# A change to a kernel

A Trainium2 kernel in raw Bass. Each change is traced through the code before it is run; then its result is given, and at the end why.

## The inputs

From the reference program:

~~~python
D_MODEL = 1024
BATCH = 1
SEQ = 512
DEPTH = 2
HEAD_DIM = 64
N_RET = 6
N_NSA = 6
N_KV = 2
HPG = N_NSA // N_KV
N_GM = 4
GM_DIM = 64
RET_W = N_RET * HEAD_DIM
NSA_W = N_NSA * HEAD_DIM
GM_W = N_GM * GM_DIM
MIX_W = RET_W + NSA_W + GM_W
RET_CHUNK = 128
CMP_LEN = 32
CMP_STRIDE = 16
SEL_BLOCK = 64
N_SEL = 16
WINDOW = 512
Q_BLOCK = 128
GM_CHUNK = 128
N_BUCKETS = 32
MAX_DISTANCE = 128
ROPE_THETA = 10000.0
D_FF = -(-8 * D_MODEL // (3 * 256)) * 256
SPLIT_SIZES = (RET_W, RET_W, RET_W, RET_W, NSA_W, 3 * 2 * N_KV * HEAD_DIM, 3 * N_NSA, 2 * GM_W)
IN_W = sum(SPLIT_SIZES)
EPS = 1e-6
BIG = 1e9
NEG = -1e30
GRID_W = 64
CTX_LEN = 256
N_MIXERS = 2
N_DN_LAYERS = (DEPTH + N_MIXERS - 1) // N_MIXERS
N_DA_LAYERS = DEPTH // N_MIXERS
DN_HEADS = 8
DN_DK = 128
DN_DV = 128
DN_CONV = 5
DN_CHUNK = 64
DA_HEADS = 8
DA_DIM = 64
DA_QBLOCK = 128
ROPE_BASE = 10000.0
FFN_HIDDEN = -(-(8 * D_MODEL) // (3 * 256)) * 256
DEEPNORM_ALPHA = (2.0 * DEPTH) ** 0.25
LN_EPS = 1e-5
def setup_inputs(seed=0):
    out = dict(first_inputs(seed))
    for name, value in second_inputs(seed + 1).items():
        if name != "x":
            out[name + "_2"] = value
    return out
def setup_inputs(seed=0):
    import zlib
    import numpy as np
    out = dict(_drawn_inputs(seed))
    spreads = {}
    factors = {'nsa_q_gain': 8.0,
     'nsa_k_gain': 8.0,
     'gm_b': 6.254,
     'ffn_norm': 2.891,
     'ada_b_2': 6.155,
     'dn_norm_g_2': 31.318,
     'da_lambda_2': 4.493,
     'da_subln_g_2': 30.404,
     'rel_bias': 2.91}
    for name, (base, spread) in spreads.items():
        noise = np.random.default_rng([zlib.crc32(name.encode()), seed]).standard_normal(out[name].shape)
        drawn = base * np.exp(spread * noise) if base else spread * noise
        out[name] = jnp.asarray(drawn.astype(out[name].dtype))
    for name, factor in factors.items():
        out[name] = (out[name] * factor).astype(out[name].dtype)
    return out
~~~

## The kernel

This version passes the check below. Parts that the changes do not touch are left out, as marked.

~~~python
import math
import numpy as np
import concourse.bass as bass
from concourse import mybir
from concourse.alu_op_type import AluOpType as ALU
F32 = mybir.dt.float32
F32R = mybir.dt.float32r
ACT = mybir.ActivationFunctionType
AX = mybir.AxisListType
P = 128
EPS = 1e-6
D = 1024
KT = D // P
# ... lines 14 to 16 left out
NT2 = (SEQ + CTX) // P
# ... lines 18 to 37 left out
HALF = 4
# ... lines 39 to 44 left out
N_SM = _at
# ... lines 46 to 53 left out
    out, at = {}, 0
# ... lines 55 to 58 left out
C2, N_C2 = table(("tri", 256), ("gmask", 256), ("imask", 256), ("b16", 64), ("corner16", 64), ("eye", 64), ("zero_eye", 64), ("norm_g", 128),
                  ("ln", 48))
DN, N_DN = table(("conv", 60), ("alog", 8), ("dt", 8))
N_WAB = 2 * 16
C3, N_C3 = table(("subln_column", 1))
C0 = {"ident": (0, 128), "ones": (128, 128)}
# ... lines 65 to 70 left out
class Arena:
    def __init__(self, tensor, start, end):
        self.tensor, self.at, self.end = tensor, start, end
    def take(self, *shape):
        n = int(np.prod(shape))
        start, self.at = self.at, self.at + n
        assert self.at <= self.end, (self.at, self.end)
        v = self.tensor[:, start:start + n]
        if len(shape) == 2:
            v = v.rearrange("p (a b) -> p a b", b=shape[1])
        elif len(shape) == 3:
            v = v.rearrange("p (a b c) -> p a b c", b=shape[1], c=shape[2])
        return v
class Chained:
    def __init__(self, eng, sem):
        self.eng, self.sem, self.n = eng, sem, 0
    def link(self, instruction):
        self.n += 1
        instruction.then_inc(self.sem, 1)
        self.eng.wait_ge(self.sem, self.n)
def cols(table, tile, name, *shape):
    at, n = table[name]
    v = tile[:, at:at + n]
    if len(shape) == 2:
        v = v.rearrange("p (a b) -> p a b", b=shape[1])
    return v
class Semaphores:
    def __init__(self, nc):
        sem = nc.alloc_semaphore
# ... lines 100 to 127 left out
        self.pt_ps = sem("pt_ps")
        self.o_ps = sem("o_ps")
        self.combined_pool = sem("combined_pool")
        self.heads_copied = sem("heads_copied")
        self.mods_loaded = sem("mods_loaded")
        self.ov_ps = sem("ov_ps")
        self.ab_ps = sem("ab_ps")
        self.mods_ready = sem("mods_ready")
# ... lines 136 to 141 stand in the diff
        self.exps_ready = sem("exps_ready")
        self.pt_ready = sem("pt_ready")
        self.lam_exps_ready = sem("lam_exps_ready")
        self.lam_loaded = sem("lam_loaded")
        self.log_decay_ready = sem("log_decay_ready")
        self.qkv_silu = sem("qkv_silu")
        self.lam_sums_ready = sem("lam_sums_ready")
        self.nstd_ready = sem("nstd_ready")
# ... lines 150 to 259 left out
def build(nc, T):
# ... lines 261 to 264 left out
    S = Semaphores(nc)
    k.S = S
# ... lines 267 to 278 left out
    with nc.sbuf_tensor("arena", [P, ARENA], F32) as arena:
        pass
    hidden_operands = place("hidden_operands", ARENA, F32R)
    k.arena_operands = hidden_operands
    k.psum = nc.alloc_psum_tensor("psum", [P, 8, 512], F32)
    k.ps = k.psum[:, :, :]
    k.ring, k.ring_lo, k.hi = [[v[:, PIECE * i:PIECE * (i + 1)] for i in range(n)]
                               for v, n in ((pieces_in, RING), (pieces_lo, RING), (pieces_hi, 2))]
    k.x = Arena(x_mem, 0, NT2 * D).take(NT2, D)
    k.xt_operands = xt_operands
    xr = Arena(xt_operands, 0, 2 * KT * NT2 * P)
    k.xTh, k.xTl = xr.take(KT, NT2 * P), xr.take(KT, NT2 * P)
    k.value = lambda v: bass.AP(xt_mem, v.offset, v.ap)
    k.hs = Arena(hidden_operands, 0, 4 * SEQ).take(4, SEQ).rearrange("p (a b) c -> p a b c", b=2)
    tiles = Arena(xt_operands, 0, 2 * KT * SEQ).take(16, SEQ)
    k.hs_ring = [(k.hs[:, i, 0], k.hs[:, i, 1]) for i in range(2)] + [(tiles[:, 2 * i], tiles[:, 2 * i + 1]) for i in range(8)]
    k.hs_short = Arena(hidden_operands, 0, 4 * SEQ).take(8, 2 * P).rearrange("p (a b) c -> p a b c", b=2)
    common = Arena(arena, ARENA - N_C0 - 256, ARENA)
    arena_end = common.at
    k.c0 = common.take(N_C0)
    k.ident = cols(C0, k.c0, "ident")
    k.ones = cols(C0, k.c0, "ones")
    k.small = common.take(256)
    k.x1 = k.x[:, 0:NT1, :]
    xr = Arena(xt_operands, 0, 2 * KT * SEQ)
    k.x1h, k.x1l = xr.take(KT, SEQ), xr.take(KT, SEQ)
    k.mix = Arena(xt_mem, xr.at, xr.at + NT1 * D).take(NT1, D)
    k.back_x = x_mem[:, NT1 * D:NT2 * D]
    k.back_xt = xt_mem[:, 0:2 * KT * SEQ]
    lasting = Arena(arena, arena_end - N_C1 - N_SM - N_NSA * (512 + NT1 * 32) - NT1 * 18 - 8, arena_end)
    work_end = lasting.at
    k.c1 = lasting.take(N_C1)
    k.sm = lasting.take(N_SM)
    k.bias = lasting.take(N_NSA, 512)
    k.biasc = lasting.take(N_NSA, NT1, 32)
    k.gates = lasting.take(NT1, 18)
    k.gains = lasting.take(8)
    a = Arena(arena, 0, work_end)
# ... lines 317 to 319 left out
    b = Arena(arena, 4 * SEQ, work_end)
    k.hid = b.take(FT, SEQ)
    k.silu = b.take(2, SEQ)
    k.hn = Arena(arena, 0, work_end).take(NT1, D)
# ... lines 324 to 335 left out
    k.st = lambda h, j: bt[:, 1280 * (h % 4) + (0, 512, 896, 1152)[j]:1280 * (h % 4) + (512, 896, 1152, 1280)[j]]
# ... lines 337 to 346 left out
    ada = Arena(xt_mem, 2 * KT * SEQ, 2 * KT * SEQ + NT1 * D)
# ... lines 348 to 436 left out
def take_split(k, pe, slot, n):
    pe.wait_ge(k.S.lo_ready, n + QUARTERS if n else 1)
    return k.hi[n % 2], k.ring_lo[slot[0] % RING]
# ... lines 440 to 450 left out
def spin_pe(k, pe, moving, bank, n):
    for _ in range(n):
        signal_later(k, pe.matmul(k.ps[:, bank, :], k.ident, moving, start=True, stop=True))
# ... lines 454 to 458 left out
def split_dve(k, e, n, with_lo=True):
    dve, S = e.eng, k.S
# ... lines 461 to 466 left out
    e.link(dve.tensor_copy(k.hi[n % 2], k.ring[i]))
# ... lines 468 to 470 left out
class FirstPiece:
# ... lines 472 to 478 left out
    def copy(self, q):
        k, e = self.k, self.e
        e.eng.tensor_copy(self.part(k.hi[0], q), self.part(k.ring[self.i], q)).then_inc(e.sem, 1)
        e.n += 1
    def quarter(self):
# ... lines 484 to 492 left out
        e.eng.tensor_tensor(self.part(k.ring_lo[self.i], q), self.part(k.ring[self.i], q),
                            self.part(k.hi[0], q).bitcast(F32), ALU.subtract).then_inc(k.S.lo_ready, 1)
# ... lines 495 to 498 left out
def split_lo_dve(k, e, n, i):
    e.eng.tensor_tensor(k.ring_lo[i], k.ring[i], k.hi[n % 2].bitcast(F32), ALU.subtract).then_inc(k.S.lo_ready, 1)
# ... lines 501 to 503 left out
    act, S, T = e.eng, k.S, k.T
# ... lines 505 to 524 left out
    dve, S = e.eng, k.S
# ... lines 526 to 532 left out
    S = k.S
# ... lines 534 to 538 left out
    S = k.S
# ... lines 540 to 543 left out
    S = k.S
# ... lines 545 to 547 left out
    S = k.S
# ... lines 549 to 554 left out
def flips_pe(k, pe, h):
    S = k.S
# ... lines 557 to 561 left out
    flip = cols(C1, k.c1, "flip")
    for i, (at, n) in enumerate(((0, 512), (512, 384))):
        last = pe.matmul(k.ps[:, flip_bank(h) + i, 0:n], flip, k.hankel[:, h, at:at + n], start=True, stop=True)
    last.then_inc(S.flip_ps, 1)
def flips_dve(k, dve, h):
    S = k.S
# ... lines 568 to 572 left out
        at = 415 - P * i
        ins = dve.tensor_copy(k.biasc[:, h, i, 0:N_CMP], flipped[:, at:at + 16 * (N_CMP - 1) + 1:16])
    ins.then_inc(S.flip_taken, 1)
class Turn:
# ... lines 577 to 582 left out
    def each(self):
        return [(n, kt, t0, slice(t0 * P, (t0 + m) * P)) for n, (kt, t0, m) in enumerate(self.jobs)]
class TurnPe:
# ... lines 586 to 588 left out
    def upto(self, count):
        ahead = len(self.turn.banks)
        while self.n < min(count, len(self.turn.jobs)):
# ... lines 592 to 598 left out
            for t in range(m):
                last = self.pe.transpose(self.turn.bank(self.k, self.n)[:, t * P:(t + 1) * P],
                                         self.src[:, t0 + t, kt * P:(kt + 1) * P], self.k.ident)
# ... lines 602 to 609 left out
    act, S = e.eng, k.S
# ... lines 611 to 616 left out
def turn_scaled_dve(k, e, dst, turn, scale=None, halfway=None, before={}):
    dve, S = e.eng, k.S
    for n, kt, t0, span in turn.each():
# ... lines 620 to 623 left out
        hi, lo = dst[0][:, kt, span].bitcast(F32), dst[1][:, kt, span]
        dve.wait_ge(S.x_hi_ready, n + 1)
        if scale:
            ins = dve.scalar_tensor_tensor(lo, turn.bank(k, n), scale(kt), hi, ALU.mult, ALU.subtract)
        else:
            ins = dve.tensor_tensor(lo, turn.bank(k, n), hi, ALU.subtract)
        ins.then_inc(S.x_lo_ready, 1)
def turn_shifted_act(k, e, dst, turn, scale, shift, before={}):
    act, S = e.eng, k.S
# ... lines 633 to 638 left out
def turn_shifted_dve(k, e, dst, turn, before={}):
    dve, S = e.eng, k.S
    def rest(n):
        _, kt, t0, span = turn.each()[n]
        lo = dst[1][:, kt, span]
        dve.wait_ge(S.x_hi_ready, n + 1)
        dve.tensor_tensor(lo, k.value(lo), dst[0][:, kt, span].bitcast(F32), ALU.subtract).then_inc(S.x_lo_ready, 1)
# ... lines 646 to 656 left out
    act, S = e.eng, k.S
# ... lines 658 to 667 left out
    dve, S = e.eng, k.S
# ... lines 669 to 675 left out
    act, S = e.eng, k.S
# ... lines 677 to 682 left out
def rms_dve(k, e, name, turn, before={}):
    dve, S = e.eng, k.S
# ... lines 685 to 689 left out
    pe, S = e.eng, k.S
# ... lines 691 to 726 left out
        at = NG_AT + 2 * NG * kt
        for part, x in enumerate((k.x1h, k.x1l)):
# ... lines 729 to 736 left out
        last = pe.transpose(k.ps[:, 5, 2 * NG * t:2 * NG * (t + 1)], k.tmp[0:2 * NG, t * P:(t + 1) * P],
                            k.ident[0:2 * NG, 0:2 * NG])
# ... lines 739 to 742 left out
    act, S = e.eng, k.S
# ... lines 744 to 762 left out
def in_t_dve(k, e, _):
    dve, S = e.eng, k.S
# ... lines 765 to 775 left out
    hi, raw = gate_columns(k.hi[0]), gate_columns(k.ring[piece])
# ... lines 777 to 799 left out
def in_tok_pe(k, e, slot):
    pe, S = e.eng, k.S
    nn = len(NORM_GROUPS)
    def statistics(n):
# ... lines 804 to 806 left out
        pe.matmul(k.ps[:, n % 4, :], cols(C1, k.c1, "blk"), k.tmpv(n), start=True, stop=True).then_inc(S.stat_done, 1)
    for c in range(3):
        for part in range(2):
# ... lines 810 to 829 left out
    act, S = e.eng, k.S
# ... lines 831 to 848 left out
        out, ps = k.tok[:, t, c, :], k.ps[:, 4 + n % 4, :]
# ... lines 850 to 857 left out
    dve, S = e.eng, k.S
# ... lines 859 to 882 left out
    S = k.S
# ... lines 884 to 898 left out
    S = k.S
# ... lines 900 to 906 left out
    S = k.S
# ... lines 908 to 913 left out
        last = pe.matmul(k.ps[0:N_CMP, 7, 64 + 64 * g:128 + 64 * g], k.hidc[0:64, 2 + g, 0:N_CMP], w2v[0:64, :],
                         start=True, stop=True)
# ... lines 916 to 922 left out
    S = k.S
# ... lines 924 to 938 left out
    S = k.S
# ... lines 940 to 957 left out
    S = k.S
# ... lines 959 to 981 left out
    pe, S = e.eng, k.S
# ... lines 983 to 1026 left out
    act, S = e.eng, k.S
# ... lines 1028 to 1035 left out
def retention_dve(k, e, _):
    dve, S = e.eng, k.S
    decay = cols(C1, k.c1, "decay", 6, 512)
    def decays(p):
        for n, (j, g) in enumerate(RET_SCORES):
# ... lines 1041 to 1045 left out
            dve.tensor_tensor(k.st(h, j), ret_scores(k, j, g), decay[:, h, 0:m], ALU.mult).then_inc(S.st_ready, 1)
# ... lines 1047 to 1069 left out
def retention_scaled_dve(k, dve, e):
    dve.wait_ge(k.S.ostd_ready, 1)
    e.link(dve.reciprocal(k.small[:, 200:224], k.small[:, 176:200]))
    for p in range(RET_PAIRS):
        o = k.mix[:, :, RET_AT + P * p:RET_AT + P * p + P].rearrange("p t (g d) -> p t g d", d=64)
        factor = k.small[:, 200 + 8 * p:208 + 8 * p].rearrange("p (t g) -> p t g", g=2)
        dve.tensor_tensor(o, o, factor.unsqueeze(3).broadcast_to([P, NT1, 2, 64]), ALU.mult).then_inc(k.S.head_scaled, 1)
# ... lines 1077 to 1082 left out
def nsa_pe(k, e, slot, behind_scores):
    pe, S = e.eng, k.S
    def scores(s):
        hp, i, br = PAIRS[s]
        for g in range(2):
            rows = slice(64 * g, 64 * g + 64)
# ... lines 1089 to 1093 left out
    def turn(v):
        nk = pair_keys(v)
        for g in range(2):
# ... lines 1097 to 1099 left out
            for j in range(0, nk, P):
                m = min(P, nk - j)
                last = pe.transpose(k.ps[0:m, 4 + g, j:j + P], k.pexp(v, g)[:, j:j + m], k.ident)
# ... lines 1103 to 1132 left out
    act, S = e.eng, k.S
# ... lines 1134 to 1153 left out
def nsa_dve(k, e, behind_biased):
    dve, S = e.eng, k.S
# ... lines 1156 to 1165 left out
    for s in range(N_PAIRS + 4):
# ... lines 1167 to 1192 left out
        if ends:
# ... lines 1194 to 1196 left out
            dve.tensor_tensor(k.ovs(b), bank[:, :, 0:HD], w.unsqueeze(2).broadcast_to([P, 6, HD]),
                              ALU.mult).then_inc(S.ov_taken, 1)
def nsa_pool(k, e, _=None):
    pool, S = e.eng, k.S
# ... lines 1201 to 1214 left out
def rows_pe(k, e, slot, xT, nt, chunks, turn=None):
    pe, S = e.eng, k.S
    def product(c, part, t, i, w):
        return product3(k, pe, k.ps[:, (c * nt + t) % 8, :], pair(xT, 4 * part + i, slice(t * P, (t + 1) * P)),
                        pair(w, slice(512 * i, 512 * i + 512)), part == 0 and i == 0, part == 1 and i == 3)
    ahead = NT1 if turn else nt
    for c in range(chunks):
        for part in range(2):
# ... lines 1223 to 1225 left out
            if c == 0 and part == 0:
                for i in range(4):
# ... lines 1228 to 1230 left out
                    for t in range(ahead):
                        product(c, part, t, i, w)
            for t in range(ahead if c == 0 and part == 0 else 0, nt):
# ... lines 1234 to 1239 left out
                for i in range(4):
                    if turn and c == 0 and t % 4 == 0:
                        turn.need(4 * part + i, t)
                    last = product(c, part, t, i, w)
# ... lines 1244 to 1254 left out
    S = k.S
# ... lines 1256 to 1267 left out
    dve, S = e.eng, k.S
# ... lines 1269 to 1274 left out
def ffn_pe(k, e, slot, xT, hs, nt, between=None, late=None, turn=None):
    pe, S = e.eng, k.S
    def down(w, c, f, t):
# ... lines 1278 to 1285 left out
        last = product3(k, pe, k.ps[:, 4 * (1 - c) + t, :], pair(hs[j % len(hs)], slice(t * P, (t + 1) * P)),
                        pair(w, slice(512 * (f % 4), 512 * (f % 4) + 512)), f == 0, f == FT - 1)
        if f == FT - 1:
            last.then_inc(S.mm_done, 1)
    for f in range(FT):
# ... lines 1291 to 1293 left out
        for half in range(2):
            for kt in range(KT):
# ... lines 1296 to 1300 left out
                last = product3(k, pe, k.ps[:, 2 * (f % 2) + half, 0:nt * P], pair(w, slice(c, c + P)), pair(xT, kt),
# ... lines 1302 to 1306 left out
    for c, part in [(c, part) for c in range(2) for part in range(6)][:-2]:
# ... lines 1308 to 1318 left out
    for t, part in ((0, 4), (1, 4), (0, 5), (1, 5), (2, 4), (2, 5), (3, 4), (3, 5)):
# ... lines 1320 to 1327 left out
    act, S = e.eng, k.S
# ... lines 1329 to 1350 left out
def ffn_dve(k, e, silu, hid, hs, nt, finish, between=None, late=None, turn=None, normed=False):
    dve, S = e.eng, k.S
    def low(j):
        hi, lo = hs[j % len(hs)]
        dve.wait_ge(S.hs_hi_ready, j + 1)
        dve.tensor_tensor(lo, hid[:, j % FT, :], hi.bitcast(F32), ALU.subtract).then_inc(S.hs_ready, 1)
# ... lines 1357 to 1399 left out
    S = k.S
    buffer = n % 2 if n < len(ADA_AT) else 0
    before = n - 2 if n < len(ADA_AT) else n - 1
# ... lines 1403 to 1408 left out
    S = k.S
# ... lines 1410 to 1423 left out
    S = k.S
# ... lines 1425 to 1431 left out
def ada_turn_pe(k, pe, group, bank):
    S = k.S
# ... lines 1434 to 1436 left out
    for blk in range(4):
        last = pe.transpose(k.ps[:, bank, P * blk:P * blk + P], k.ada_out[:, group, P * blk:P * blk + P], k.ident)
    last.then_inc(S.ada_tr, 1)
def ada_take_dve(k, dve, group):
    S = k.S
# ... lines 1442 to 1446 left out
    S = k.S
# ... lines 1448 to 1452 left out
    pe, S = e.eng, k.S
# ... lines 1454 to 1473 left out
    act, S, T = e.eng, k.S, k.T
# ... lines 1475 to 1484 left out
    act, S, T = e.eng, k.S, k.T
# ... lines 1486 to 1536 left out
            lambda before: rms_dve(k, e, "ffn_norm", FFN1_TURN, before))
    squares_dve(k, e)
def place2(k, arena, arena_end, x_mem):
    lasting = Arena(arena, arena_end - 4 * D - 24 * KT - 1024 - N_C2, arena_end)
    work_end = lasting.at
    k.gt = lasting.take(4, D)
    k.hs_first = Arena(k.arena_operands, work_end, work_end + 2 * D).take(2, NT2 * P)
# ... lines 1544 to 1550 stand in the diff
    k.kc_, k.vc_ = a.take(NT2, HALF, P), a.take(NT2, HALF, P)
    k.oacc = a.take(NT2, HALF, P)
    k.dn = a.take(N_DN)
    k.stat = a.take(12, NT2 * 8)
    k.state = [a.take(HALF, P) for _ in range(2)]
    k.gate_inputs = a.take(NT2, N_WAB)
    k.norm_product = a.take(NT2, HEADS)
    k.wab = k.hs[:, 1, 1, :].rearrange("p (k c) -> p k c", c=2 * N_WAB)
    left = a.at
    b = Arena(x_mem, 0, NT2 * D)
# ... lines 1561 to 1563 left out
    b2 = Arena(arena, left, without_gates)
# ... lines 1565 to 1567 left out
    b = Arena(x_mem, 0, NT2 * D)
    b2 = Arena(arena, left, without_gates)
    b3 = Arena(k.hi_values, 0, 2 * PIECE)
    k.buf = [{}, {}]
    for d in range(2):
        for n in "t qg x0 x1 rr kd vn tb low".split():
            room = b if b.at + 512 <= b.end else b2 if b2.at + 512 <= b2.end else b3
            k.buf[d][n] = room.take(HALF, P)
        for n in "l1 l2".split():
            room = b if b.at + 512 <= b.end else b2 if b2.at + 512 <= b2.end else b3
            k.buf[d][n] = room.take(2, HALF, 64)
        k.buf[d]["l4"] = k.buf[d]["l1"]
    for d in range(2):
        room = b if b.at + 256 <= b.end else b2 if b2.at + 256 <= b2.end else b3
        k.buf[d]["wy"] = room.take(2, HALF, 32)
        for n in "z0 y1".split():
            room = b if b.at + 128 <= b.end else b2 if b2.at + 128 <= b2.end else b3
            k.buf[d][n] = room.take(HALF, 32)
        for n in "l8 lv xc w2 y2".split():
# ... lines 1587 to 1590 left out
            k.buf[d][n] = room.take(HALF, 64)
    a = Arena(arena, 0, work_end)
# ... lines 1593 to 1596 left out
    k.lnrow_at = [Arena(arena, at, at + 2 * D).take(2, D) for at in (FT * NT2 * P - 2 * D, 2 * HEADS * SEQ + 4 * D, 14 * D)]
    a = Arena(arena, 4 * SEQ, work_end)
    k.hid2 = a.take(FT, SEQ)
    k.silu2 = a.take(2, SEQ)
    k.hid_all = Arena(arena, 0, work_end).take(FT, NT2 * P)
    k.hs_all = Arena(k.xt_operands, 0, 2 * KT * NT2 * P).take(HS_ALL * 2, NT2 * P).rearrange("p (a b) c -> p a b c", b=2)
    a = Arena(arena, 0, work_end)
# ... lines 1604 to 1634 left out
def modt_act(k, e, layer, which, nt, before={}):
    turn_shifted_act(k, e, k.both(nt), FFN_TURN[nt], mod_scale(k, layer, which), mod_shift(k, layer, which), before)
def modt_dve(k, e, nt, before={}):
# ... lines 1638 to 1642 left out
def norms_in_mods_dve(k, dve, e):
    S = k.S
    dve.wait_ge(S.mods_loaded, 16)
    e.link(scales_raised_dve(k, dve, 1))
    ln = cols(C2, k.c2, "ln").rearrange("p (n w a) -> p n w a", n=3, w=2)
    part = k.small[:, 224:224 + 2 * KT].rearrange("p (a b) -> p a b", b=2)
    for n, (layer, which) in enumerate(NORMED):
        shift, scale = k.modcol[:, layer, 3 * which, :, :], k.modcol[:, layer, 3 * which + 1, :, :]
        e.link(dve.tensor_tensor(part, scale, ln[:, n, 1, :].unsqueeze(2).broadcast_to([P, KT, 2]), ALU.mult))
        e.link(dve.tensor_tensor(shift, shift, part, ALU.add))
        e.link(dve.tensor_tensor(scale, scale, ln[:, n, 0, :].unsqueeze(2).broadcast_to([P, KT, 2]), ALU.mult))
# ... lines 1654 to 1664 left out
def park_act(k, e):
    act, S, T = e.eng, k.S, k.T
    def constants():
        act.dma_start(k.wab_raw, T["wab"]).then_inc(S.loaded, 16)
        act.dma_start(k.c2, T["c2"]).then_inc(S.loaded, 16)
# ... lines 1670 to 1674 left out
    modt_act(k, e, 0, 0, NT2, before={4: [constants]})
    act.wait_ge(S.loaded, 48)
G_, BETA, PRE, TOT, EPRE, ETOT, NBE, EKD, NBETA, TA, TB, TC = range(12)
def st_(k, i):
    return k.stat[:, i, :].rearrange("p (t c) -> p t c", c=8)
N_QKV = 3 * HALF
# ... lines 1681 to 1683 left out
def head_columns_pe(k, pe, slot, n, segs, turn=None, between=None):
    S = k.S
# ... lines 1686 to 1689 left out
    for s, (at, m, _) in enumerate(segs):
        for kt in range(KT):
# ... lines 1692 to 1696 left out
            last = product3(k, pe, k.ps[:, 2 * (n % 2) + s, 0:m], pair(k.w, slice(col, col + P)),
                            pair((k.xTh, k.xTl), kt, slice(at, at + m)), kt == 0, kt == KT - 1)
# ... lines 1699 to 1705 left out
    for s, (at, m, _) in enumerate(SEGS):
# ... lines 1707 to 1711 left out
def gate_turns_pe(k, pe):
    pe.wait_ge(k.S.tok_taken, 1)
    for t in range(NT2):
        last = pe.transpose(k.ps[:, 6, 2 * N_WAB * t:2 * N_WAB * (t + 1)], k.ab[0:2 * N_WAB, t * P:(t + 1) * P],
                            k.ident[0:2 * N_WAB, 0:2 * N_WAB])
    last.then_inc(k.S.ab_ps, 1)
def decay_sums_pe(k, pe):
    pe.wait_ge(k.S.log_decay_ready, 1)
    g = st_(k, G_)
    for d in range(2):
        pe.matmul(k.ps[:, 7, 24 * d:24 * d + 24], cols(C2, k.c2, "tri", 2, P)[:, d, :], g[:, :, 4 * d:4 * d + 4],
# ... lines 1723 to 1725 left out
    S = k.S
# ... lines 1727 to 1730 left out
        last = pe.matmul(qkv_sums(k, v)[:, t:t + 1], k.sqr[v % 2][:, t * P:(t + 1) * P], k.ones[:, 0:1],
                         start=True, stop=True)
    last.then_inc(S.stat_done, 1)
def head_turned_pe(k, pe, v):
    S = k.S
    pe.wait_ge(S.qkv_silu, v + 1)
    if v >= 5:
        pe.wait_ge(S.tr_taken_act, first_turns(k) + v - 4)
    for t in range(NT2):
        last = pe.transpose(k.ps[:, 6 + t // 4, (t % 4) * P:(t % 4) * P + P], qkv_dst(k, v)[:, t * P:(t + 1) * P], k.ident)
# ... lines 1741 to 1746 stand in the diff
    for n in range(N_QKV + 2):
        if n == N_QKV:
            pe.wait_ge(k.S.mm_taken, N_QKV - 1)
        if n < N_QKV:
            head_columns_pe(k, pe, slot, n, SEGS, turn,
                            between=(lambda: squares_summed_pe(k, pe, n - 2)) if 2 <= n < 10 else None)
        if n == 1 and k.half == 0:
            pe.wait_ge(k.S.tr_taken_act, 2 * KT)
            gate_products_pe(k, pe)
        if n == 2 and k.half == 0:
# ... lines 1757 to 1762 stand in the diff
            head_turned_pe(k, pe, n - 2)
    spin_pe(k, pe, k.c2[:, 0:512], 0, 2)
def qkv_sums(k, v):
    return k.ps[:, 4 + v % 2, 448:448 + NT2]
def qkv_factors(k, v):
    return k.small[:, 128 + NT2 * v:128 + NT2 * (v + 1)]
def group_factors(k, g):
    return k.small[:, 128 + HALF * NT2 * g:128 + HALF * NT2 * (g + 1)]
def by_tile(v):
    return v.rearrange("p (h t) -> p t h", t=NT2)
def log_norms(k):
    return k.small[:, 176:176 + HALF * NT2]
def inverse_norms(k):
    return k.small[:, 200:200 + HALF * NT2]
def gate_values_act(k, act, e):
    S = k.S
    act.wait_ge(S.neg_abs_ready, 1)
    e.link(act.activation(k.stat[:, TB, :], k.stat[:, TB, :], ACT.Exp))
    act.activation(k.stat[:, TB, :], k.stat[:, TB, :], ACT.Ln, bias=k.ones[:, 0:1]).then_inc(S.softplus_ready, 1)
    act.activation(st_(k, BETA), k.gate_inputs[:, :, 16 * k.half + 8:16 * k.half + 16],
                   ACT.Sigmoid).then_inc(S.softplus_ready, 1)
def decay_factors_act(k, act):
    S = k.S
    act.wait_ge(S.prefix_ready, 1)
    act.activation(k.stat[:, EPRE, :], k.stat[:, PRE, :], ACT.Exp)
    act.activation(k.stat[:, ETOT, :], k.stat[:, TOT, :], ACT.Exp)
    act.activation(k.stat[:, EKD, :], k.stat[:, TA, :], ACT.Exp).then_inc(S.exps_ready, 1)
def qkv_act(k, e, _):
    act, S = e.eng, k.S
    if k.half == 0:
        park_act(k, e)
    e.link(act.activation(k.small[:, 0:8], cols(DN, k.dn, "alog"), ACT.Exp))
    act.wait_ge(S.padding_ready, 2)
    taps = cols(DN, k.dn, "conv", 12, 5)
    for n in range(N_QKV + 2):
        if 1 <= n <= N_QKV:
# ... lines 1799 to 1808 left out
        if n < N_QKV:
# ... lines 1810 to 1833 left out
        if n == N_QKV:
# ... lines 1835 to 1837 left out
def gate_weights_dve(k, dve, e):
    hi, lo = k.wab[:, :, 0:N_WAB], k.wab[:, :, N_WAB:2 * N_WAB]
    e.link(dve.tensor_copy(hi, k.wab_raw))
    dve.tensor_tensor(lo, k.wab_raw, hi.bitcast(F32), ALU.subtract).then_inc(k.S.hs_ready, 1)
def gate_inputs_dve(k, dve, e):
    S = k.S
# ... lines 1844 to 1847 left out
    dt = cols(DN, k.dn, "dt").unsqueeze(1).broadcast_to([P, NT2, 8])
    e.link(dve.tensor_tensor(st_(k, TA), k.gate_inputs[:, :, 16 * k.half:16 * k.half + 8], dt, ALU.add))
    e.link(dve.tensor_scalar(k.stat[:, TC, :], k.stat[:, TA, :], -1.0, None, ALU.mult))
    dve.tensor_tensor(k.stat[:, TB, :], k.stat[:, TC, :], k.stat[:, TA, :], ALU.min).then_inc(S.neg_abs_ready, 1)
def log_decay_dve(k, dve, e):
    S = k.S
    dve.wait_ge(S.softplus_ready, 1)
    e.link(dve.scalar_tensor_tensor(k.stat[:, TC, :], k.stat[:, TA, :], 0.0, k.stat[:, TB, :], ALU.max, ALU.add))
    e.link(dve.tensor_scalar(k.stat[:, TC, :], k.stat[:, TC, :], -1.0, None, ALU.mult))
    dve.tensor_tensor(st_(k, G_), st_(k, TC), k.small[:, 0:8].unsqueeze(1).broadcast_to([P, NT2, 8]),
                      ALU.mult).then_inc(S.log_decay_ready, 1)
def decay_sums_dve(k, dve, e):
    S = k.S
    dve.wait_ge(S.decay_ps, 1)
    for d in range(2):
        dve.tensor_copy(st_(k, PRE)[:, :, 4 * d:4 * d + 4], k.ps[:, 7, 24 * d:24 * d + 24].rearrange("p (t c) -> p t c", c=4))
    e.link(dve.tensor_copy(k.stat[:, TOT, :], k.ps[:, 7, 48:96]))
def norms_folded_dve(k, dve, e):
    S = k.S
    queries, keys = group_factors(k, 0), group_factors(k, 1)
    dve.tensor_tensor(k.norm_product[:, :, HALF * k.half:HALF * k.half + HALF], by_tile(queries), by_tile(keys), ALU.mult)
    e.link(dve.reciprocal(inverse_norms(k), keys))
    dve.wait_ge(S.softplus_ready, 2)
    for d in range(2):
        half = slice(4 * d, 4 * d + 4)
        dve.scalar_tensor_tensor(st_(k, NBETA)[:, :, half], st_(k, BETA)[:, :, half], -1.0, by_tile(inverse_norms(k)),
                                 ALU.mult, ALU.mult)
    dve.wait_ge(S.nstd_ready, 1)
    for d in range(2):
        half = slice(4 * d, 4 * d + 4)
        ins = dve.scalar_tensor_tensor(st_(k, PRE)[:, :, half], by_tile(log_norms(k)), 0.5, st_(k, PRE)[:, :, half],
                                       ALU.mult, ALU.add)
    e.link(ins)
    dve.tensor_tensor(k.stat[:, TA, :], k.stat[:, TOT, :], k.stat[:, PRE, :], ALU.subtract).then_inc(S.prefix_ready, 1)
def qkv_dve(k, e, _):
    dve, S = e.eng, k.S
# ... lines 1884 to 1887 left out
        dve.wait_ge(S.loaded, 16 * 3)
        gate_weights_dve(k, dve, e)
    first.rest()
    dve.wait_ge(S.x_parked, 16)
    for i in range(2):
        for at, end in ((0, 2), (514, 518), (774, 776)):
            dve.memset(k.raw[i][:, at:end], 0.0)
# ... lines 1895 to 1900 stand in the diff
        if n == 5:
            decay_sums_dve(k, dve, e)
        if 3 <= n <= 10:
            v = n - 3
            dve.wait_ge(S.stat_done, v + 1)
            dve.tensor_scalar(qkv_factors(k, v), qkv_sums(k, v), EPS, None, ALU.add).then_inc(S.head_ms_ready, 1)
        dve.wait_ge(S.mm_taken, n + 1)
# ... lines 1908 to 1911 left out
                e.link(ins)
        ins.then_inc(S.convolved, 1)
        if n == 2:
            gate_inputs_dve(k, dve, e)
        if n == 3:
            log_decay_dve(k, dve, e)
        if n == 6 and k.half == 0:
# ... lines 1919 to 1924 stand in the diff
CHUNKS = ((4, 5, 0, 1, 2, 3), (5, 4, 3, 2, 1, 0))
def order(text):
    return [(w.rstrip("'")[:-2], int(w.rstrip("'")[-1]), w.count("'")) for w in text.split()]
ORDERS = {
    "pe": order("a3.0' x4.0' a1.1' x8.0' ks.1' wy.0' x2.1' a2.1' qk.1' xx0.0' a3.1' z0.0' x4.1' y1.0' o1.1' x8.1' "
      "xx1.0' gb.0 wy.1' w2.0' y2.0' gb.1 xx0.1' xx2.0' z0.1' y1.1' vn.0' xx1.1' o1.0' w2.1' y2.1' o2.0' "
      "xx2.1' su.0' vn.1' kk.0 o2.1' qk.0 kk.1 ul.0 su.1' a1.0 ks.0 a2.0 x2.0 ul.1 "),
    "dve": order("diff.0 wya.1' diff.1 v2a.0' v2a.1' t1.0' t2.0' s2.0' low0.0 low.0 qg.0 ulm.0 t2.1' low0.1 lvm.0 "
# ... lines 1933 to 1938 left out
    at = {}
# ... lines 1940 to 1949 left out
TAKEN = dict(gb="diff", kk="low0", qk="qg", ul="lvm", a1="l2c", x2="x2a", a2="l4c", x4="x4a", a3="l8c", x8="x8a", wy="wya", xx0="xf", z0="z0c", y1="y1c", xx1="v1c", w2="w2c", y2="y2c", xx2="v2a", ks="r1", vn="vnc", o1="t1", o2="t2", su="s2")
# ... lines 1951 to 1953 left out
    place, last = {}, {}
# ... lines 1955 to 1962 left out
PLACE = rings()
class Steps:
# ... lines 1965 to 1980 left out
    def done(self, instruction):
        instruction.then_inc(self.events[self.name], 1)
def runs(s):
    return 0 <= s < N_STEPS
def bank(k, name, s, d):
    return k.ps[:, PLACE[name, s, d][0], :].rearrange("p (h c) -> p h c", c=P)
def small(k, name, s, d):
    return k.ps[:, PLACE[name, s, d][0], 0:128].rearrange("p (h c) -> p h c", c=32)
def small2(k, name, s, d):
    return k.ps[:, PLACE[name, s, d][0], 0:256].rearrange("p (a h c) -> p a h c", a=2, c=32)
def middle2(k, name, s, d):
    return bank(k, name, s, d).rearrange("p h (x c) -> p (h x c)", c=64).rearrange("p (a h c) -> p a h c", a=2, c=64)
def middle(k, name, s, d):
    return k.ps[:, PLACE[name, s, d][0], 0:256].rearrange("p (h c) -> p h c", c=64)
BLOCKS = tuple(slice(32 * n, 32 * n + 32) for n in range(4))
PAIRED = (slice(0, 64), slice(64, P))
def inner(r):
    return slice(r.start % 64, r.start % 64 + 32)
def halves(d):
    return (slice(0, 64), slice(64, P)) if d == 0 else (slice(64, P), slice(0, 64))
def quarters(d):
    return tuple((BLOCKS[n + d], BLOCKS[n + 1 - d]) for n in (0, 2))
def x_of(k, s, d):
    return k.buf[d][f"x{s % 2}"]
def low_of(k, s, d):
    return k.buf[d]["low"]
# ... lines 2007 to 2013 stand in the diff
        if before:
            st.seen(TAKEN[before[0]], *before[1:])
        elif name in IN_BLOCKS:
            pe.wait_ge(k.S.padding_ready, 1)
        st.begin(name, s, d, needs)
    def product(s, d, name, lhs, rhs, *needs):
        if not runs(s):
            return
        ready(s, d, name, needs)
        for h in range(HALF):
            out = bank(k, name, s, d)[:, h, :]
            if rhs is None:
                last = pe.transpose(out, lhs(s, d, h), k.ident)
            else:
                last = pe.matmul(out, lhs(s, d, h), rhs(s, d, h), start=True, stop=True)
        st.done(last)
    def blocks(out, lhs, rhs, tiles=BLOCKS):
        for h in range(HALF):
# ... lines 2032 to 2034 left out
    def within(d, name):
        return lambda h, r: k.buf[d][name][r, h, inner(r)]
    def of(d, name, a=None):
        return lambda h, r: k.buf[d][name][r, h, :] if a is None else k.buf[d][name][r, a, h, :]
    def x(s, d, h):
        return x_of(k, s, d)[:, h, :]
    def b(name):
# ... lines 2042 to 2053 stand in the diff
        product(s, d, "qk", chunk(k.kT), chunk(k.qT))
    def ul(s, d):
        if not runs(s):
            return
        ready(s, d, "ul", ("low",))
        low, out = low_of(k, s, d), middle2(k, "ul", s, d)
        for h in range(HALF):
            for r in PAIRED:
                pe.matmul(out[r, 0, h, :], low[r, h, r], eye[r, :], start=True, stop=True)
        for r in PAIRED:
            last = pe.matmul(out[r, 1, :, :], eye[r, :], low[r, :, r], start=True, stop=True)
        st.done(last)
    def square(s, d, name, src, *needs):
        if not runs(s):
            return
        ready(s, d, name, needs)
        out = middle2(k, name, s, d)
        blocks(out[:, 1, :, :], of(d, src, 0), of(d, src, 1), PAIRED)
        st.done(blocks(out[:, 0, :, :], of(d, src, 1), of(d, src, 0), PAIRED))
# ... lines 2073 to 2076 left out
    def single(s, d, name, lhs, rhs, *needs):
        if not runs(s):
            return
        ready(s, d, name, needs)
        st.done(blocks(middle(k, name, s, d), lhs, rhs, PAIRED))
# ... lines 2082 to 2089 left out
    def wy(s, d):
        if not runs(s):
            return
        ready(s, d, "wy", ("x8a",))
        out = small2(k, "wy", s, d)
        blocks(out[:, 0, :, :], within(d, "xc"), lambda h, r: eye[r, inner(r)])
        st.done(blocks(out[:, 1, :, :], within(d, "lv"), within(d, "xc")))
    def xx0(s, d):
        if not runs(s):
            return
        ready(s, d, "xx0", ("wya",))
        for h in range(HALF):
# ... lines 2102 to 2104 left out
        st.done(last)
    def z0(s, d):
        if not runs(s):
            return
        ready(s, d, "z0", ())
        st.done(blocks(small(k, "z0", s, d), of(d, "wy", 1), of(d, "wy", 0)))
    def y1(s, d):
        if not runs(s):
            return
        ready(s, d, "y1", ("xf",))
        low, x = low_of(k, s, d), x_of(k, s, d)
        for h in range(HALF):
# ... lines 2117 to 2119 left out
        st.done(last)
    def xx1(s, d):
        if not runs(s):
            return
        ready(s, d, "xx1", ("y1c",))
        for h in range(HALF):
# ... lines 2126 to 2128 left out
        st.done(last)
    def corner(s, d, name, lhs, rhs, *needs):
        if not runs(s):
            return
        ready(s, d, name, needs)
        rows, _ = halves(d)
        for h in range(HALF):
            last = pe.matmul(middle(k, name, s, d)[rows, h, :], lhs(h), rhs(h), start=True, stop=True)
        st.done(last)
    def w2(s, d):
        rows, _ = halves(d)
        corner(s, d, "w2", lambda h: x_of(k, s, d)[rows, h, rows], lambda h: k.ident[rows, rows], "v1c")
    def y2(s, d):
        rows, others = halves(d)
        corner(s, d, "y2", lambda h: low_of(k, s, d)[others, h, rows], lambda h: x_of(k, s, d)[others, h, others])
    def xx2(s, d):
        rows, _ = halves(d)
        corner(s, d, "xx2", lambda h: k.buf[d]["w2"][rows, h, :], lambda h: k.buf[d]["y2"][rows, h, :], "y2c")
    def ks(s, d):
        product(s, d, "ks", chunk(k.kT), state, "-s2")
    def vn(s, d):
        product(s, d, "vn", x, b("rr"), "v2a")
    def o1(s, d):
        product(s, d, "o1", chunk(k.qT), state, "-s2")
    def o2(s, d):
        product(s, d, "o2", b("qg"), b("vn"), "vnc")
    def su(s, d):
        product(s, d, "su", b("kd"), b("vn"), "kd")
    for t in range(N_STEPS + 1):
        a3(t - 1, 0); x4(t - 1, 0); a1(t - 1, 1); x8(t - 1, 0); ks(t - 1, 1); wy(t - 1, 0); x2(t - 1, 1)
        a2(t - 1, 1); qk(t - 1, 1); xx0(t - 1, 0); a3(t - 1, 1); z0(t - 1, 0); x4(t - 1, 1); y1(t - 1, 0)
        o1(t - 1, 1); x8(t - 1, 1); xx1(t - 1, 0); gb(t, 0); wy(t - 1, 1); w2(t - 1, 0); y2(t - 1, 0); gb(t, 1)
# ... lines 2161 to 2164 left out
def scan_act(k, e, _):
    act = e.eng
    st = Steps(k, act, "act")
    act.dma_start(k.dn, k.T["dn"][1:3][bass.ds(k.half, 1)].rearrange("a p n -> (a p) n")).then_inc(k.S.loaded, 16)
    def apply(s, d, name, dst, src, func, scale, *needs):
        if not runs(s):
            return
        st.begin(name, s, d, needs)
        st.done(act.activation(k.buf[d][dst], src, func, scale=scale))
    def copy(s, d, name, dst, src, *needs):
        if runs(s):
# ... lines 2176 to 2180 left out
    def copy2(s, d, name, dst, src, *needs):
        if runs(s):
            apply(s, d, name, dst, middle2(k, src, s, d), ACT.Copy, 1.0, *needs)
    def copy1(s, d, name, dst, src, *needs):
        if runs(s):
# ... lines 2186 to 2190 left out
    def l8c(s, d):
        if runs(s):
            apply(s, d, "l8c", "l8", middle(k, "a3", s, d), ACT.Copy, 1.0, "a3")
    def xf(s, d):
        if runs(s):
            st.begin("xf", s, d, ("xx0",))
            st.done(act.activation(x_of(k, s, d), bank(k, "xx0", s, d), ACT.Copy))
    def z0c(s, d):
        copy1(s, d, "z0c", "z0", "z0", "z0")
    def y1c(s, d):
        if runs(s):
            st.begin("y1c", s, d, ("y1",))
            for rows, _ in quarters(d):
                last = act.activation(k.buf[d]["y1"][rows, :, :], small(k, "y1", s, d)[rows, :, :], ACT.Copy)
            st.done(last)
    def v1c(s, d):
        if runs(s):
            st.begin("v1c", s, d, ("xx1",))
            for rows, others in quarters(d):
                last = act.activation(x_of(k, s, d)[rows, :, others], small(k, "xx1", s, d)[rows, :, :], ACT.Copy)
            st.done(last)
    def half_copy(s, d, name, src, *needs):
        if runs(s):
            rows, _ = halves(d)
            st.begin(name, s, d, needs)
            st.done(act.activation(k.buf[d][src][rows, :, :], middle(k, src, s, d)[rows, :, :], ACT.Copy))
# ... lines 2217 to 2227 left out
    for d in range(2):
        st.seen("oa", N_STEPS - 1, d)
# ... lines 2230 to 2232 left out
def heads(v):
    return v.unsqueeze(1).broadcast_to([P, HALF, P])
def step_column(k, i, s, d):
    return st_(k, i)[:, CHUNKS[d][s], 4 * d:4 * d + 4].unsqueeze(2).broadcast_to([P, HALF, P])
def scan_dve(k, e, _):
    dve = e.eng
    st = Steps(k, dve, "dve")
# ... lines 2240 to 2242 left out
    def tt(s, d, name, dst, a, b, op, *needs):
        if not runs(s):
            return
        st.begin(name, s, d, needs)
        st.done(dve.tensor_tensor(dst, a, b, op))
    def ps(name, s, d):
        return bank(k, name, s, d) if runs(s) else None
    def col(i, s, d):
        return step_column(k, i, s, d) if runs(s) else None
    def diff(s, d):
        tt(s, d, "diff", k.buf[d]["t"], ps("gb", s, d), col(PRE, s, d), ALU.subtract, "gb")
# ... lines 2254 to 2261 left out
    def ulm(s, d):
        if runs(s):
            mask = cols(C2, k.c2, "b16").unsqueeze(1).broadcast_to([P, 2 * HALF, 64])
            tt(s, d, "ulm", k.buf[d]["l1"].rearrange("p a h c -> p (a h) c"),
               middle2(k, "ul", s, d).rearrange("p a h c -> p (a h) c"), mask, ALU.mult, "ul")
    def lvm(s, d):
        if runs(s):
            mask = cols(C2, k.c2, "corner16").unsqueeze(1).broadcast_to([P, HALF, 64])
            tt(s, d, "lvm", k.buf[d]["lv"], middle2(k, "ul", s, d)[:, 1, :, :], mask, ALU.mult, "ulm")
    def grow(s, d, name, src, *needs):
        if runs(s):
# ... lines 2273 to 2280 left out
    def wya(s, d):
        if runs(s):
            plus = cols(C2, k.c2, "zero_eye", 2, 32).unsqueeze(2).broadcast_to([P, 2, HALF, 32])
            tt(s, d, "wya", k.buf[d]["wy"], small2(k, "wy", s, d), plus, ALU.add, "wy")
    def v2a(s, d):
        if runs(s):
            rows, others = halves(d)
            st.begin("v2a", s, d, ("xx2",))
            st.done(dve.tensor_copy(x_of(k, s, d)[rows, :, others], middle(k, "xx2", s, d)[rows, :, :]))
# ... lines 2290 to 2306 left out
def scan_pool(k, e, _):
    pool = e.eng
    st = Steps(k, pool, "pool")
    imask = cols(C2, k.c2, "imask", 2, P)
    gmask = cols(C2, k.c2, "gmask", 2, P)
    e.link(pool.memset(k.oacc, 0.0))
    def tt(s, d, name, dst, a, b, op, *needs):
        if not runs(s):
            return
        st.begin(name, s, d, needs)
        st.done(pool.tensor_tensor(dst, a, b, op))
    def chunk(v, s, d):
        return v[:, CHUNKS[d][s], :, :] if runs(s) else None
    def col(i, s, d):
        return step_column(k, i, s, d) if runs(s) else None
# ... lines 2322 to 2326 left out
    def x1(s, d):
        tt(s, d, "x1", k.buf[d]["xc"], k.buf[d]["l1"][:, 0, :, :], cols(C2, k.c2, "eye").unsqueeze(1).broadcast_to([P, HALF, 64]),
# ... lines 2329 to 2335 left out
    def oa(s, d):
        if runs(s):
            st.seen("oa", s - 1, 1 - d)
# ... lines 2339 to 2344 left out
    act, S = e.eng, k.S
# ... lines 2346 to 2351 left out
def head_norm_dve(k, e, mix, nt, sq, gain, floors, split=()):
    dve, S = e.eng, k.S
# ... lines 2354 to 2365 left out
    for t in range(nt):
        o = mix[:, t, :].rearrange("p (h c) -> p h c", c=P)
        e.link(dve.tensor_tensor(o, o, k.small[:, 8 * t:8 * t + 8].unsqueeze(2).broadcast_to([P, 8, P]), ALU.mult))
        e.link(dve.tensor_tensor(o, o, gain.unsqueeze(1).broadcast_to([P, 8, P]), ALU.mult))
# ... lines 2370 to 2372 left out
    act, S, T = e.eng, k.S, k.T
# ... lines 2374 to 2384 left out
def z_dve(k, e, _):
    dve, S = e.eng, k.S
    FirstPiece(k, e).rest()
    split_dve(k, e, 1)
    head_norm_dve(k, e, k.omix, NT2, k.osq2, cols(C2, k.c2, "norm_g"),
# ... lines 2390 to 2395 left out
def proj_pe(k, e, slot, arg):
# ... lines 2397 to 2401 left out
    spin_pe(k, e.eng, k.c2[:, 0:512], 4 if nt > NT1 else 0, 5)
def subln_column(k, src):
    return (lambda kt: cols(C3, k.c3, "subln_column")) if src == "a" else None
# ... lines 2405 to 2408 left out
def proj_dve(k, e, arg):
    src, nt = arg
    first = FirstPiece(k, e)
    before = {q: [first.quarter] for q in range(QUARTERS)}
    if src == "a":
        def scaled(h):
            def step():
                o = k.amix[:, :, P * h:P * h + P]
                rstd = k.small[:, 0:8 * NT1].rearrange("p (t h) -> p t h", h=8)[:, :, h]
                e.eng.tensor_tensor(o, o, rstd.unsqueeze(2).broadcast_to([P, NT1, P]), ALU.mult).then_inc(k.S.head_scaled, 1)
            return step
        before = {0: [scaled(0), scaled(1), first.quarter], 1: [scaled(2), first.quarter], 2: [scaled(3), first.quarter],
                  3: [scaled(4), scaled(5), scaled(6), scaled(7), first.quarter]}
# ... lines 2422 to 2428 left out
def gated_add_dve(k, e, jobs, gate, t0, nt, bank_of):
    dve, S = e.eng, k.S
    for n in jobs:
# ... lines 2432 to 2434 left out
        dve.tensor_tensor(k.rt[:, n % 2, :], k.ps[:, bank_of(n), :], row, ALU.mult).then_inc(S.mm_taken, 1)
        dve.wait_ge(S.mm_taken, n + 1)
        xs = k.x[:, t, 512 * c:512 * c + 512]
        dve.scalar_tensor_tensor(xs, xs, ALPHA, k.rt[:, n % 2, :], ALU.mult, ALU.add).then_inc(S.x_added, 1)
# ... lines 2439 to 2454 left out
    dve, S = e.eng, k.S
# ... lines 2456 to 2462 left out
    act, S = e.eng, k.S
    act.wait_ge(S.var_ready, 1)
    act.activation(k.small[:, 120:120 + nt], k.small[:, 112:112 + nt], ACT.Sqrt).then_inc(S.dev_ready, 1)
def normed_act(k, e, index, nt, rows):
    act, S = e.eng, k.S
# ... lines 2468 to 2470 left out
    act.dma_start(rows, k.T["ln"][index:index + 1].broadcast_to([P, 2, D])).then_inc(S.rows_loaded, 16)
def normed_dve(k, e, nt):
    dve, S = e.eng, k.S
# ... lines 2474 to 2477 left out
    pool, S = e.eng, k.S
# ... lines 2479 to 2483 left out
    S, x = k.S, k.x[:, t, :]
# ... lines 2485 to 2491 left out
    act, S = e.eng, k.S
# ... lines 2493 to 2500 left out
def last_dve(k, e, n):
    dve, S = e.eng, k.S
    c, t = divmod(n, NT1)
    half = slice(512 * c, 512 * c + 512)
    x, xs = k.x[:, t, :], k.x[:, t, half]
    dve.wait_ge(S.mm_done, n + 1)
    dve.tensor_tensor(k.rt[:, n % 2, :], k.ps[:, 4 * (1 - c) + t, :], k.gt[:, 2, half], ALU.mult).then_inc(S.mm_taken, 1)
    dve.wait_ge(S.mm_taken, n + 1)
    dve.scalar_tensor_tensor(xs, xs, ALPHA, k.rt[:, n % 2, :], ALU.mult, ALU.add).then_inc(S.x_added, 1)
# ... lines 2510 to 2517 left out
    e.link(dve.scalar_tensor_tensor(x, x, k.small[:, 80 + 2 * t:81 + 2 * t], k.last_rows[:, 0, :], ALU.subtract, ALU.mult))
# ... lines 2519 to 2522 left out
def ffn3_pe(k, e, slot, _):
    spin_pe(k, e.eng, k.c2[:, 0:512], 3, 2)
    ffn_pe(k, e, slot, k.both(NT1), k.hs_ring, NT1, turn=normed_turn_pe(k, e.eng, NT1))
def ffn3_act(k, e, _):
    normed_act(k, e, 2, NT1, k.lnrow_at[2])
    modt_act(k, e, 1, 1, NT1)
    e.eng.dma_start(k.last_rows, k.T["ln"][3:4].broadcast_to([P, 2, D])).then_inc(k.S.loaded, 16)
# ... lines 2530 to 2550 left out
def ffn_all_pe(k, e, slot, _):
    pe, S = e.eng, k.S
    xT = k.both(NT2)
    spin_pe(k, pe, k.c2[:, 0:512], 3, 2)
    turn = normed_turn_pe(k, pe, NT2)
    for f in range(FT):
# ... lines 2557 to 2559 left out
        for half in range(2):
            for s, (at, m) in enumerate(ALL_SEGS):
                for kt in range(KT):
# ... lines 2563 to 2567 left out
                    last = product3(k, pe, k.ps[:, 4 * (f % 2) + 2 * half + s, 0:m], pair(w, slice(c, c + P)),
                                    pair(xT, kt, slice(at, at + m)), kt == 0, kt == KT - 1)
        piece_used(k, slot)
        last.then_inc(S.gate_ps, 1)
    def down(w, c, part, i, t):
# ... lines 2573 to 2580 left out
        last = product3(k, pe, k.ps[:, bank, :],
                        pair(hs_whole(k, j), slice(t * P, (t + 1) * P)),
                        pair(w, slice(512 * i, 512 * i + 512)), f == 0, f == FT - 1)
# ... lines 2584 to 2586 left out
        for part in range(6):
# ... lines 2588 to 2603 left out
    act, S = e.eng, k.S
# ... lines 2605 to 2623 left out
def ffn_all_dve(k, e, _):
    dve, S = e.eng, k.S
# ... lines 2626 to 2629 left out
    def low(j):
        dve.wait_ge(S.hs_hi_ready, j + 1)
        hi, lo = hs_whole(k, j)
        dve.tensor_tensor(lo, k.hid_all[:, j % FT, :], hi.bitcast(F32), ALU.subtract).then_inc(S.hs_ready, 1)
# ... lines 2634 to 2659 left out
    pe, S = e.eng, k.S
# ... lines 2661 to 2669 left out
        for part in range(2):
# ... lines 2671 to 2692 left out
def dap_act(k, e, _):
    act, S, T = e.eng, k.S, k.T
# ... lines 2695 to 2698 left out
    act.dma_start(k.lamt[:, 0:128].rearrange("p (a b) -> p a b", b=64), T["lam"][0:1].broadcast_to([P, 2, 64])).then_inc(S.lam_loaded, 16)
    act.dma_start(k.rb.rearrange("p (a b) -> p a b", b=64)[:, 0:2, :], T["lam"][1:2].broadcast_to([P, 2, 64])).then_inc(S.lam_loaded, 16)
# ... lines 2701 to 2725 left out
    dve, S = e.eng, k.S
# ... lines 2727 to 2756 left out
    pe, S = e.eng, k.S
# ... lines 2758 to 2764 left out
        for at, m, _ in SEGS:
# ... lines 2766 to 2805 left out
    act, S = e.eng, k.S
# ... lines 2807 to 2811 left out
        at = HALF_KEYS * part
# ... lines 2813 to 2829 left out
    dve, S = e.eng, k.S
    n = len(AUNITS)
    def lowest(u, c):
        at = 2 * u + c
# ... lines 2834 to 2862 left out
    part = 1.0 - LAMBDA_INIT
# ... lines 2864 to 2869 left out
    pool, S = e.eng, k.S
# ... lines 2871 to 2952 left out
        at, n = C1[name]
# ... lines 2954 to 2979 left out
        def put(name, a, rows=P):
# ... lines 2981 to 2988 left out
        at = SM["w2k"][0]
# ... lines 2990 to 3028 left out
def gate_weights(w):
    pick = [4 * D + 16 * m + 8 * d + HALF * half + h for half in range(2) for m in range(2) for d in range(2) for h in range(HALF)]
# ... lines 3031 to 3087 left out
~~~

## The check

Each version is built for the chip and then run in the instruction-level simulator with its race detector on. The run must end, and the outputs must be finite and agree with the reference within bounds. A version can fail by a data race, a semaphore race, a deadlock, NaN or inf, wrong values, a read of memory that it has not written, or a refusal by the build. The simulator fills memory that was never written with NaN and refuses most reads of bytes that still belong to an earlier tile.

## Change 1, to the kernel above

~~~diff
--- before.py
+++ after.py
@@ -136,6 +136,7 @@
         self.ab_done = sem("ab_done")
         self.softplus_ready = sem("softplus_ready")
         self.prefix_ready = sem("prefix_ready")
+        self.prefix_turned = sem("prefix_turned")
         self.convolved = sem("convolved")
         self.decay_ps = sem("decay_ps")
         self.neg_abs_ready = sem("neg_abs_ready")
@@ -1544,7 +1545,10 @@
     without_gates = lasting.at
     k.mod_all = lasting.take(DEPTH * 96)
     k.modcol = k.mod_all.rearrange("p (l w a b) -> p l w a b", l=DEPTH, w=6, b=2)
+    rt_at = lasting.at
     k.rt = lasting.take(2, 512)
+    rows = Arena(k.arena_operands, rt_at, rt_at + 1024)
+    k.prefix_rows, k.pick = rows.take(512), rows.take(512)[:, 0:2 * NT2]
     k.c2 = lasting.take(N_C2)
     a = Arena(arena, 0, without_gates)
     k.qT, k.kT = a.take(HALF, NT2 * P), a.take(HALF, NT2 * P)
@@ -1741,6 +1745,24 @@
     last.then_inc(S.tr_done, 1)
 def first_turns(k):
     return 2 * KT if k.half == 0 else 0
+ROW_PARTS = (slice(0, 2 * NT2), slice(64, 64 + 2 * NT2))
+ROWS_END = 64 + 2 * NT2
+def prefixes_turned_pe(k, pe):
+    pe.wait_ge(k.S.prefix_ready, 1)
+    for part in ROW_PARTS:
+        for h in range(HALF):
+            last = pe.matmul(k.ps[part, 4, h * P:(h + 1) * P],
+                             k.stat[:, PRE, :].rearrange("p (a h) -> p a h", h=HALF)[:, :, h], k.ident, start=True, stop=True)
+    last.then_inc(k.S.prefix_turned, 1)
+def prefix_pick_dve(k, dve, e):
+    dve.memset(k.rt[:, 0, :], 0.0)
+    e.link(dve.tensor_copy(k.pick, cols(C2, k.c2, "eye")[:, 0:2 * NT2]))
+def prefix_rows_dve(k, dve, e):
+    dve.wait_ge(k.S.prefix_turned, 1)
+    hi, lo = [k.prefix_rows[part, :] for part in ROW_PARTS]
+    dve.tensor_copy(hi, k.ps[ROW_PARTS[0], 4, :])
+    e.link(dve.tensor_copy(lo, k.ps[ROW_PARTS[1], 4, :]))
+    e.link(dve.tensor_tensor(lo, k.ps[ROW_PARTS[1], 4, :], lo.bitcast(F32), ALU.subtract))
 def qkv_pe(k, e, slot, _):
     pe = e.eng
     turn = modt_turn_pe(k, pe, NT2) if k.half == 0 else None
@@ -1757,6 +1779,8 @@
             gate_turns_pe(k, pe)
         if n == 4:
             decay_sums_pe(k, pe)
+        if n == N_QKV:
+            prefixes_turned_pe(k, pe)
         if n == N_QKV + 1:
             spin_pe(k, pe, k.c2[:, 0:512], 0, 5)
         if n >= 6:
@@ -1895,6 +1919,7 @@
         dve.memset(k.conv[i][:, 512:516], 0.0).then_inc(S.padding_ready, 1)
     taps = cols(DN, k.dn, "conv", 12, 5)
     split_dve(k, e, 1)
+    prefix_pick_dve(k, dve, e)
     for n in range(N_QKV):
         if n % 2 == 0 and 2 <= n < N_QKV - 2:
             split_dve(k, e, n // 2 + 1)
@@ -1919,6 +1944,7 @@
             norms_in_mods_dve(k, dve, e)
         if n == 10:
             norms_folded_dve(k, dve, e)
+    prefix_rows_dve(k, dve, e)
     dve.wait_ge(S.exps_ready, 1)
     dve.tensor_tensor(k.stat[:, NBE, :], k.stat[:, NBETA, :], k.stat[:, EPRE, :], ALU.mult)
 N_STEPS = NT2
@@ -2007,7 +2033,6 @@
 def scan_pe(k, e, slot, _):
     pe = e.eng
     st = Steps(k, pe, "pe")
-    prefix = st_(k, PRE)
     eye = cols(C2, k.c2, "eye")
     def ready(s, d, name, needs):
         before = PLACE[name, s, d][1]
@@ -2042,12 +2067,15 @@
         return lambda s, d, h: k.buf[d][name][:, h, :]
     def chunk(v):
         return lambda s, d, h: v[:, h, CHUNKS[d][s] * P:(CHUNKS[d][s] + 1) * P]
-    def prefixes(s, d, h):
-        return prefix[:, CHUNKS[d][s], 4 * d + h:4 * d + h + 1].broadcast_to([P, P])
     def state(s, d, h):
         return k.state[d][:, h, :]
     def gb(s, d):
-        product(s, d, "gb", prefixes, None)
+        if not runs(s):
+            return
+        ready(s, d, "gb", ())
+        at = 2 * CHUNKS[d][s] + d
+        st.done(pe.matmul(k.ps[:, PLACE["gb", s, d][0], :], k.pick[0:ROWS_END, at:at + 1].broadcast_to([ROWS_END, P]),
+                          k.prefix_rows[0:ROWS_END, :], start=True, stop=True))
     def kk(s, d):
         product(s, d, "kk", chunk(k.kT), chunk(k.kT))
     def qk(s, d):
~~~

### Trace

1. The hunks in order.
- New semaphore `prefix_turned`.
- `place2`: `k.prefix_rows` (512 columns) and `k.pick` (12 columns at +512) are float32r views through `k.arena_operands`, over the bytes of `k.rt` in `arena`.
- New `ROW_PARTS`, `ROWS_END`, `prefixes_turned_pe` (bank 4), `prefix_pick_dve` (`k.rt[:, 0, :]`, `k.pick`), `prefix_rows_dve` (bank 4 into `k.prefix_rows`).
- `qkv_pe`: `prefixes_turned_pe` at `n == N_QKV`.
- `qkv_dve`: `prefix_pick_dve` before the loop, `prefix_rows_dve` after it.
- `scan_pe`: `prefix` and `prefixes` removed; `gb` becomes one float32r matmul in place of four transposes.

2. Numbers. NT2 = (512 + 256)/128 = 6, HALF = 4, N_QKV = 12. `ROW_PARTS` are partitions 0..11 and 64..75, and `ROWS_END` = 76. `k.stat[:, PRE, :]` has 48 columns with index 8t + 4d + h. The rearrangement `p (a h)` gives a = 2t + d, 12 values at step 4.

3. Values of the turn. `lhsT` is [128, 12] and `rhs` is `k.ident`, so out[a, j] = PRE[j, a, h] in columns h·128..h·128+127 of bank 4. Each matmul has `start=True` and nothing accumulates. The Trainium skill, "PSUM — Partial Sum Buffer", states that the first-matmul flag clears bits and not data, so the four column blocks survive one another. The output start partitions 0 and 64 are legal column positions. Both operands start at partition 0, so only one row tile writes the bank.

4. Values of `gb`. `at = 2 * CHUNKS[d][s] + d` gives 8 for s=0, d=0; 11 for s=0, d=1; 0 for s=2, d=0; and 1 for s=5, d=1. All are below 12. The output is out[m, n] = sum over r of pick[r, at]·prefix_rows[r, n]. The old transpose gave out[m, h, j] = PRE[j, t, 4d+h]. The new form matches if `pick[:, at]` has ones at rows `at` and `64 + at`. "eye" has 64 columns and is used as `eye[r, :]` for both halves in `PAIRED`, so it holds a 64-wide identity in each half. The sum is hi + lo, where lo = ps − rounded(ps). Rows 12..63 meet zeros of `pick`, and they must still be finite and written, which is the memset's task. The arithmetic agrees with the old result.

5. Waits on `prefix_ready`. The DVE increments it in `norms_folded_dve` at n = 10, after `nstd_ready` and `stat_done` up to v = 7. The PE raises the latter inside `head_columns_pe` at n = 9. The PE waits at n = 12, after its column products. `nstd_ready` comes from ACT lines left out. The DVE's n = 11 needs `mm_taken` 12, which follows PE work at n = 11, before the new wait. `prefix_rows_dve` waits on `prefix_turned` 1, raised by the last matmul; matmuls complete in program order. No cycle is visible in the printed lines. The constant 1 follows the use of `prefix_ready` with constant 1 by `decay_factors_act`. The clearing of semaphores between phases is left out.

6. Bank 4 against earlier users. `qkv_sums(k, v)` lies in bank 4 + v % 2, columns 448..453. Bank 4 is last read for v = 6 by the DVE at n = 9, with `.then_inc(S.head_ms_ready, 1)`. The DVE then runs linked instructions and raises `prefix_ready` at n = 10, which the PE waits for. The links in `norms_folded_dve` wait on later DVE instructions, so that read lies behind a completed successor on a strict FIFO queue. After the turn, the PE writes bank 0 (`spin_pe`) and banks 6 and 7 (`head_turned_pe`), not bank 4. This closes on `pe.wait_ge(k.S.prefix_ready, 1)`.

7. PRE reads. The last PRE writes are linked by `e.link(ins)` before the instruction that raises `prefix_ready`, so the PE reads final values. ACT reads PRE in parallel, which is read against read in SBUF.

8. Is `k.rt` free during the qkv and scan phases? It comes from `lasting` after `without_gates`, and `a` and `b2` end at `without_gates`. `k.rt` is used in `gated_add_dve` and `last_dve`, which are later phases. `hidden_operands` has the size ARENA, and `k.hs_first` addresses it with arena offsets, so the views alias the same bytes. No other user is printed.

9. Memset against the later copies. `dve.memset(k.rt[:, 0, :], 0.0)` has no increment, but the following `tensor_copy` into `k.pick` is linked, and many waits come before `prefix_rows_dve`. The write-after-write on rows 0..11 and 64..75 is behind that link. In `prefix_rows_dve`, hi and lo are disjoint partitions. The lo copy is linked before the subtraction that reads it, and the subtraction takes one PSUM input and one SBUF input, both at partition 64. The last write is linked too. The phase boundary to `scan_pe` is left out; NBE, written last without an increment, also crosses it.

10. Who writes rows 12..63 under the name read? The matmul reads `k.prefix_rows[0:76, :]`, a float32r operand of `hidden_operands`. Rows 0..11 and 64..75 are written under that name by rounding copies. Rows 12..63 are written only by the memset through `k.rt`, a float32 view of the different tensor `arena`. Two questions follow. First, does the build require every producer of a float32r matmul operand to write float32r? The kernel produces all such operands with float32r outputs (`tensor_copy(k.hi...)`, `lo` subtractions), and this producer writes float32. The Trainium skill does not say. Second, does the simulator count those bytes as belonging to `arena` and refuse the read under `hidden_operands`? The check refuses reads of bytes that still belong to an earlier tile. The printed code has `k.value = lambda v: bass.AP(xt_mem, v.offset, v.ap)`, which `turn_shifted_dve` uses to read `lo` under the float32 name; the writer of those bytes is left out. How `place` registers aliases is also left out. The fact that stands: 52 rows × 512 columns are read under a name that never wrote them.

11. Operand legality of `gb`. The stationary operand is [76, 128] with step 0, and the old transpose also fed a broadcast of step 0. The moving operand is [76, 512] and the output is one full bank. K = 76 starts at partition 0. `pick` at an odd column `at` is 4-byte aligned. No printed rule is broken. `k.pick` is written under its own name on all 128 partitions.

12. Weighing. Values, waits and bank 4 all close. The open place is step 10: the padding rows are zeroed under `arena` and read under `hidden_operands`, on every schedule, at the first `gb`. The memset was routed through `k.rt`, and in physical bytes it gives exactly the zeros needed. The kernel aliases the two names widely: `k.hs` overlays bytes that `arena` views use in other phases, though there each is rewritten under its reading name first. Here the rows are not rewritten, so the last owner of those bytes is `arena` when `gb` reads them. The forecast is a refused read at the first `gb`; a pass is the close alternative if aliased names share ownership, and a refusal by the build over a float32 producer comes third.

Verdict before the run: it reads memory that it has not written, or goes out of bounds (chance of passing: 42 in 100).

### Result

The version read memory that it had not written, or went out of bounds.

~~~text
RuntimeError: Attempt to read data for sbuf tensor hidden_operands (id: 14) accessed memory that's potentially conflicting with
  - arena (line 280, 
~~~

## Trying a fix

Step 10 found it: `hidden_operands` (id 14) is the name `gb` reads, and `arena` (line 280, then cut) likely still owns memset rows 12..63. Zeros written through `k.prefix_rows` itself are needed; scaling the loaded "eye" supplies them. `k.pick` has no such slip.

~~~diff
--- before.py
+++ after.py
@@ -1756,5 +1756,5 @@
     last.then_inc(k.S.prefix_turned, 1)
 def prefix_pick_dve(k, dve, e):
-    dve.memset(k.rt[:, 0, :], 0.0)
+    e.link(dve.tensor_scalar(k.prefix_rows, cols(C2, k.c2, "eye")[:, 0:1].broadcast_to([P, 512]), 0.0, None, ALU.mult))
     e.link(dve.tensor_copy(k.pick, cols(C2, k.c2, "eye")[:, 0:2 * NT2]))
 def prefix_rows_dve(k, dve, e):
~~~

All 128 rows of `k.prefix_rows` are then zeroed under the name `gb` reads, by a float32r output, and rows 0..11 and 64..75 are overwritten later. The source is finite and already read by the next copy, so no new load is awaited. The added link counts through `e.n`. Left are a second fault behind the stopped read, in the later scan or in the second half, and a refusal of the broadcast source. A pass is more likely. Chance of passing: 80 in 100.

The patched version passed the check.

The run confirms that rows 12..63 no longer meet the refusal and that no second fault shows in the simulator; the patched version was not run on a chip. It quiets the check: the old memset left the same zeros in the same bytes. The source and the float32r output were both accepted. The added `e.link` gives up the unlinked start of the next copy, and no run tested that link alone.

## Why change 1 failed

The rule comes from the message and the check's description: bytes last written under one tensor are refused to most reads under another, this matmul's among them. Before the change `gb` read `k.stat` through `prefix`, and `k.stat` is written and read under the one tensor it is taken from. By the printed views the addresses and the zeros are the same either way, so only the checker objects (`place` is left out).

The trace in hindsight. Step 10 decided it. The results settle the second of its doubts, aliased names do not share ownership; on the first they show only that the build accepted this float32 memset, written under `arena`, since the failing version reached the simulator. Step 12 ranked a pass as close because `place` is left out. Steps 5, 6, 8 and 9 rested on left-out lines (`nstd_ready`, semaphore clearing, other users of bank 4 and of `k.rt`, the phase boundary), and step 4 inferred the content of "eye" from its use; the patched version bears these out in the simulator only. Step 12's remark that `k.hs` is rewritten first also rested on left-out lines.

To carry over. When a change adds a view through a second tensor that aliases the same SBUF bytes, check that every byte of each read, zero padding included, was last written under the tensor being read.
